# A change to a kernel

A Trainium2 kernel in Tile. Each change is traced through the code before it is run; then its result is given, and at the end why.

## The inputs

From the reference program:

~~~python
D_MODEL = 1024
BATCH = 1
SEQ = 1024
DEPTH = 1
CHUNK = 64
N_MEM = 256
N_MIXERS = 3
MIXER_W = D_MODEL
GDN_DK = 128
GDN_DV = 128
GDN_HEADS = MIXER_W // GDN_DV
GDN_KW = GDN_HEADS * GDN_DK
GDN_VW = GDN_HEADS * GDN_DV
GDN_QKV = 2 * GDN_KW + GDN_VW
CONV_K = 4
ML_DQK = 64
ML_DV = 128
ML_HEADS = MIXER_W // ML_DV
ML_KW = ML_HEADS * ML_DQK
ML_VW = ML_HEADS * ML_DV
SB_DH = 64
SB_HEADS = MIXER_W // SB_DH
SB_W = SB_HEADS * SB_DH
SB_BLOCK = 128
MEM_HEADS = 4
MEM_DH = 128
MEM_W = MEM_HEADS * MEM_DH
MIX_W = MIXER_W + MEM_W
GDN_IN = GDN_QKV + GDN_VW + 2 * GDN_HEADS + MEM_W
ML_IN = 2 * ML_KW + 2 * ML_VW + 2 * ML_HEADS + MEM_W
SB_IN = 3 * SB_W + MEM_W
D_FF = -(-8 * D_MODEL // (3 * 256)) * 256
N_GDN = (DEPTH + 2) // N_MIXERS
N_ML = (DEPTH + 1) // N_MIXERS
N_SB = DEPTH // N_MIXERS
EPS = 1e-6
kernel_name = "hybrid_gdn_mlstm_stickbreak_mem_trunk"
_drawn_inputs = setup_inputs
def setup_inputs(seed: int = 0) -> dict:
    key = jax.random.key(seed)
    ks = jax.random.split(key, 24)
    dt = jnp.exp(jax.random.uniform(ks[14], (N_GDN, GDN_HEADS), jnp.float32,
                                    minval=math.log(1e-3), maxval=math.log(1e-1)))
    return {
        "x": jax.random.normal(ks[0], (BATCH, SEQ, D_MODEL), jnp.float32),
        "mem": jax.random.normal(ks[1], (BATCH, N_MEM, D_MODEL), jnp.float32),
        "mem_norm": _gain(ks[2], (D_MODEL,)),
        "norm_pre_mix": _gain(ks[3], (DEPTH, D_MODEL)),
        "norm_post_mix": _gain(ks[4], (DEPTH, D_MODEL)),
        "norm_pre_ffn": _gain(ks[5], (DEPTH, D_MODEL)),
        "norm_post_ffn": _gain(ks[6], (DEPTH, D_MODEL)),
        "w_mem_kv": _w(ks[7], (DEPTH, D_MODEL, 2 * MEM_W), D_MODEL),
        "w_out": _w(ks[8], (DEPTH, MIX_W, D_MODEL), MIX_W),
        "w_ffn_in": _w(ks[9], (DEPTH, D_MODEL, 2 * D_FF), D_MODEL),
        "w_ffn_out": _w(ks[10], (DEPTH, D_FF, D_MODEL), D_FF),
        "gdn_w_in": _w(ks[11], (N_GDN, D_MODEL, GDN_IN), D_MODEL),
        "gdn_conv": _w(ks[12], (N_GDN, CONV_K, GDN_QKV), CONV_K),
        "gdn_a_log": jnp.log(jax.random.uniform(ks[13], (N_GDN, GDN_HEADS), jnp.float32, minval=1.0, maxval=16.0)),
        "gdn_dt_bias": dt + jnp.log(-jnp.expm1(-dt)),
        "gdn_out_norm": _gain(ks[15], (N_GDN, GDN_DV)),
        "ml_w_in": _w(ks[16], (N_ML, D_MODEL, ML_IN), D_MODEL),
        "ml_i_bias": 0.1 * jax.random.normal(ks[17], (N_ML, ML_HEADS), jnp.float32),
        "ml_f_bias": jax.random.uniform(ks[18], (N_ML, ML_HEADS), jnp.float32, minval=3.0, maxval=6.0),
        "ml_out_norm": _gain(ks[19], (N_ML, ML_DV)),
        "sb_w_in": _w(ks[20], (N_SB, D_MODEL, SB_IN), D_MODEL),
    }
def setup_inputs(seed=0):
    import zlib
    import numpy as np
    out = dict(_drawn_inputs(seed))
    spreads = {}
    factors = {'mem_norm': 8.0,
     'norm_post_mix': 3.5,
     'norm_pre_ffn': 3.261,
     'norm_post_ffn': 16.415,
     'gdn_out_norm': 20.37}
    for name, (base, spread) in spreads.items():
        noise = np.random.default_rng([zlib.crc32(name.encode()), seed]).standard_normal(out[name].shape)
        drawn = base * np.exp(spread * noise) if base else spread * noise
        out[name] = __import__('jax').numpy.asarray(drawn.astype(out[name].dtype))
    for name, factor in factors.items():
        out[name] = (out[name] * factor).astype(out[name].dtype)
    return out
~~~

## The kernel

This version passes the check below. Parts that the changes do not touch are left out, as marked.

~~~python
from contextlib import ExitStack
import numpy as np
import concourse.bass as bass
import concourse.tile as tile
from concourse import mybir
from concourse._compat import with_exitstack
F32 = mybir.dt.float32
F32R = mybir.dt.float32r
F16 = mybir.dt.float16
AF = mybir.ActivationFunctionType
ALU = mybir.AluOpType
AX = mybir.AxisListType
P = 128
S = 1024
D = 1024
NT = S // P
ND = D // P
H = 8
MH = 4
NM = 256
DFF = 2816
NF = DFF // P
HF = 512
EPS = 1e-6
# ... lines 25 to 31 stand in the diff
    nc = tc.nc
    PS = bass.MemoryType.PSUM
    const = ctx.enter_context(tc.tile_pool(name="const", bufs=1))
    ps = ctx.enter_context(tc.tile_pool(name="ps", bufs=1, space=PS))
    wp = ctx.enter_context(tc.tile_pool(name="wp", bufs=2))
    dram = ctx.enter_context(tc.tile_pool(name="dram", bufs=1, space=bass.MemoryType.DRAM))
    grow_d = dram.tile([H * NT, P], F32, name="grow_d")
    y_d = [dram.tile([P, S], F32, name=f"y_d{i}") for i in range(H + MH)]
    km_d = [dram.tile([P, NM], F32, name=f"km_d{i}") for i in range(MH)]
    vm_d = [dram.tile([P, HF], F32, name=f"vm_d{i}") for i in range(2)]
    h_d = [dram.tile([P, D], F32, name=f"h_d{i}") for i in range(NT)]
    def load_const(src, shape, dt, name):
        t = const.tile(shape, dt, name=name)
        nc.sync.dma_start(t, src)
        return t
    ident = load_const(a["ident"], [P, P], F32, "ident_sb")
    gcol = load_const(a["gcols"], [P, 3, ND], F32, "gcols_sb")
    epsc = const.tile([P, 8], F32, name="epsc")
# ... lines 50 to 56 stand in the diff
    small = ctx.enter_context(tc.tile_pool(name="small", bufs=2))
    def split(raw, shape, hitag, lotag, hb=None, lb=None, lo_eng=None):
        hi = wp.tile(shape, F32R, tag=hitag, name=hitag, bufs=hb)
        lo = wp.tile(shape, F32R, tag=lotag, name=lotag, bufs=lb)
        nc.scalar.copy(hi, raw)
        (lo_eng or nc.gpsimd).tensor_tensor(out=lo, in0=raw, in1=hi.bitcast(F32), op=ALU.subtract)
        return hi, lo
    def load_split(src, shape=(P, ND, P), zero_cols=None):
        raw = wp.tile(list(shape), F32, tag="raw", name="raw", bufs=2)
        if zero_cols is not None:
            nc.gpsimd.memset(raw, 0.0)
            nc.sync.dma_start(raw[:, :, :zero_cols], src)
        else:
            nc.sync.dma_start(raw, src)
        return split(raw, list(shape), "whi", "wlo", hb=3, lb=3)
    specs = [("ab", a["w_ab"])] + [("t", a["w_k"][i]) for i in range(MH)] + [("v", a["w_v"][i]) for i in range(ND // 2)]
    for h in range(H):
# ... lines 74 to 80 stand in the diff
    def next_w(idx=[0]):
        while len(wq) < min(idx[0] + 1 + AHEAD, len(specs)):
            kind, src = specs[len(wq)]
            wq.append(load_split(src, shape={"v": (P, 2, HF), "r": (P, D)}.get(kind, (P, ND, P)),
                                 zero_cols=16 if kind == "ab" else None))
        idx[0] += 1
        return wq[idx[0] - 1]
    def mm3(ps, whi, wlo, uhi, ulo, first, last):
        nc.tensor.matmul(ps, whi, uhi, start=first, stop=False)
# ... lines 90 to 107 stand in the diff
            w = nt * P
            nc.scalar.activation(hi_of(dt), pt[:, :w], AF.Copy, scale=g)
            nc.vector.scalar_tensor_tensor(out=lo_of(dt), in0=pt[:, :w], scalar=g,
                                           in1=hi_of(dt).bitcast(F32),
                                           op0=ALU.mult, op1=ALU.subtract)
    def rms_rows(src_tile, xn):
        junk = xp.tile([P, D], F32, tag="xj", name="xj")
        ss = small.tile([P, 1], F32, tag="ss", name="ss", bufs=6)
        nc.scalar.activation(junk, src_tile, AF.Square, accum_out=ss)
        rs = small.tile([P, 1], F32, tag="rstd", name="rstd", bufs=6)
        rstd_into(rs, ss, 1.0 / D, 1)
        nc.vector.tensor_scalar(out=xn, in0=src_tile, scalar1=rs, scalar2=None, op0=ALU.mult)
    for hf in range(2):
        xs = []
        for n in range(4):
            t = xp.tile([P, D], F32, tag="xin", name="xin", bufs=8)
            nc.sync.dma_start(t, a["x"][(hf * 4 + n) * P:(hf * 4 + n + 1) * P, :])
            rms_rows(t, t)
            xs.append(t)
        norm_transpose(xs, 0, lambda dt: uhi[hf][:, dt, :], lambda dt: ulo[hf][:, dt, :], 4)
    tri = load_const(a["tri"], [P, P], F32, "tri_sb")
    ident16 = load_const(a["ident16"], [P, P], F16, "ident16_sb")
    lvmask = load_const(a["lvmask"], [P, len(LEVELS), 64], F16, "lvmask_sb")
    mu = load_const(a["mu"], [P, P], F16, "mu_sb")
    convw = load_const(a["convw"], [P, 24, 4], F32, "convw_sb")
    onorm = load_const(a["onorm"], [P, 1], F32, "onorm_sb")
    alog = load_const(a["alog"].broadcast_to([P, H]), [P, H], F32, "alog_sb")
    dtb = load_const(a["dtb"].broadcast_to([P, H]), [P, H], F32, "dtb_sb")
    ones = const.tile([P, P], F32, name="ones_sb")
    nc.gpsimd.memset(ones, 1.0)
# ... lines 138 to 144 stand in the diff
            yield hf, pj
# ... lines 146 to 152 stand in the diff
    nc.vector.tensor_copy(ab, pab[:, :16 * NT].rearrange("p (n c) -> p c n", c=16))
    a_in = ab[:, 0:H, :]
    b_in = ab[:, H:2 * H, :]
    shp = [P, H, NT]
    def ct(name):
        return const.tile(shp, F32, name=name)
    def tmp(name):
        return xp.tile(shp, F32, tag=name, name=name, bufs=1)
    beta, neg_eg, eg_last, eg_tot, gc = ct("beta"), ct("neg_eg"), ct("eg_last"), ct("eg_tot"), ct("gc")
    t1 = tmp("t1")
    nc.scalar.activation(t1, b_in, AF.Exp, scale=-1.0)
    nc.vector.tensor_scalar(out=t1, in0=t1, scalar1=1.0, scalar2=None, op0=ALU.add)
    nc.vector.reciprocal(beta, t1)
# ... lines 166 to 169 left out
    nc.vector.scalar_tensor_tensor(out=na, in0=mx, scalar=-2.0, in1=adt, op0=ALU.mult, op1=ALU.add)
    nc.scalar.activation(e1, na, AF.Exp)
# ... lines 172 to 175 left out
    nc.vector.reciprocal(r1, d1)
    nc.vector.tensor_scalar(out=l1, in0=l1, scalar1=tiny, scalar2=None, op0=ALU.add)
    nc.vector.tensor_tensor(out=l1, in0=l1, in1=r1, op=ALU.mult)
    nc.vector.tensor_tensor(out=l1, in0=l1, in1=e1, op=ALU.mult)
    nc.vector.tensor_tensor(out=sp, in0=l1, in1=mx, op=ALU.add)
    ea = tmp("ea")
    nc.scalar.activation(ea[:, :, 0], alog, AF.Exp)
    nc.vector.tensor_scalar(out=ea[:, :, 1], in0=ea[:, :, 0], scalar1=-1.0, scalar2=None, op0=ALU.mult)
# ... lines 184 to 190 stand in the diff
    eg = tmp("eg")
    nc.scalar.activation(eg, gc, AF.Exp)
    nc.vector.tensor_scalar(out=neg_eg, in0=eg, scalar1=-1.0, scalar2=None, op0=ALU.mult)
    nc.scalar.activation(eg_tot.rearrange("p h n -> p (h n)"), pg[:, 64:128], AF.Exp)
    dl = tmp("dl")
# ... lines 196 to 202 stand in the diff
    nc.sync.dma_start(grow_d, grt)
    mp = xp
    mhi = mp.tile([P, ND, NM], F32R, name="mhi", bufs=1)
    mlo = mp.tile([P, ND, NM], F32R, name="mlo", bufs=1)
    ms = []
    for n in range(2):
        t = mp.tile([P, D], F32, tag="xin", name="min", bufs=8)
        nc.sync.dma_start(t, a["mem"][n * P:(n + 1) * P, :])
        rms_rows(t, t)
        ms.append(t)
# ... lines 213 to 225 stand in the diff
            dt = d2 * 2 + k
            for m in range(2):
                mh_ = mhi[:, dt, m * P:(m + 1) * P]
                ml_ = mlo[:, dt, m * P:(m + 1) * P]
                nc.tensor.matmul(pvm[m], mh_, whi[:, k, :], start=(dt == 0), stop=False)
                nc.tensor.matmul(pvm[m], mh_, wlo[:, k, :], start=False, stop=False)
                nc.tensor.matmul(pvm[m], ml_, whi[:, k, :], start=False, stop=(dt == ND - 1))
    for m in range(2):
        vm = mp.tile([P, HF], F32, tag="vm", name="vm")
        nc.vector.tensor_copy(vm, pvm[m])
        nc.sync.dma_start(vm_d[m], vm)
    s0.close()
    hp = s1.enter_context(tc.tile_pool(name="hp", bufs=1, side="right", reuse_waits="tile"))
    s1p = ExitStack()
    pp = s1p.enter_context(tc.tile_pool(name="pp", bufs=2, side="right", reuse_waits="tile"))
    C4 = 4
# ... lines 242 to 246 left out
    def u4(tag, bufs, dt=F32, name=None):
        return hp.tile([P, C4, P], dt, tag=tag, name=name or tag, bufs=bufs)
    def flat(t):
        return t.rearrange("p n c -> p (n c)")
    def b3(t):
        return t.rearrange("p (n c) -> p n c", c=P)
    def bc(col):
        return col.unsqueeze(2).broadcast_to([P, C4, P])
    def conv_silu(ct_i):
        cb = pp.tile([P, S + 4], F32, tag="cb", name="cb")
        nc.gpsimd.memset(cb[:, 0:4], 0.0)
        for hf, pj in proj():
            nc.scalar.copy(cb[:, 4 + hf * HF:4 + (hf + 1) * HF], pj)
        cv = pp.tile([P, NT, P], F32, tag="cv", name="cv", bufs=4)
        cf = flat(cv)
        w = convw[:, ct_i, :]
        nc.vector.tensor_scalar(out=cf, in0=cb[:, 4:], scalar1=w[:, 3:4], scalar2=None, op0=ALU.mult)
        for j in (2, 1, 0):
            nc.vector.scalar_tensor_tensor(out=cf, in0=cb[:, 1 + j:1 + j + S], scalar=w[:, j:j + 1],
                                           in1=cf, op0=ALU.mult, op1=ALU.add)
# ... lines 267 to 273 stand in the diff
    def sumsq(pt):
        ss = small.tile([P, C4], F32, tag="ss8", name="ss8", bufs=4)
        junk = u4("sq", 2, name="junk")
        for n in range(C4):
            nc.scalar.activation(junk[:, n, :], pt[:, n * P:(n + 1) * P], AF.Square, accum_out=ss[:, n:n + 1])
        return ss
    def p_k(h, st):
        st["kT"] = conv_silu(8 + h)
    def p_vq(h, st):
        st["vT"] = conv_silu(16 + h)
        st["qT"] = conv_silu(h)
    def p_z(h, st):
        zs = pp.tile([P, S], F32, tag="zs", name="zs")
# ... lines 287 to 299 stand in the diff
        kg = u4("kg", 3)
        nc.gpsimd.tensor_tensor(out=kg, in0=kh, in1=bc(eg_last[:, h, n0:n0 + C4]), op=ALU.mult)
        gr = u4("gr", 3)
        nc.sync.dma_start(flat(gr), grow_d[h * NT + n0:h * NT + n0 + C4, :].rearrange("n i -> (n i)")
                          .unsqueeze(0).broadcast_to([P, HF]))
        E = u4("E", 3)
        nc.gpsimd.tensor_tensor(out=E, in0=gr, in1=bc(gc[:, h, n0:n0 + C4]), op=ALU.subtract)
        nc.gpsimd.affine_select(out=E, in_=E, pattern=[[0, C4], [1, P]], compare_op=ALU.is_ge,
                                fill=-30000.0, base=0, channel_multiplier=-1)
# ... lines 309 to 315 stand in the diff
            nc.vector.scalar_tensor_tensor(out=at[:, n, :], in0=pkk[:, n * P:(n + 1) * P],
                                           scalar=beta[:, h, n0 + n:n0 + n + 1], in1=E[:, n, :],
                                           op0=ALU.mult, op1=ALU.mult)
        nc.gpsimd.affine_select(out=at, in_=at, pattern=[[0, C4], [1, P]], compare_op=ALU.not_equal,
                                fill=1.0, base=0, channel_multiplier=-1)
        ah = u4("ah", 2, F16)
        al = u4("al", 2, F16)
        nc.scalar.copy(flat(ah), flat(at))
        nc.gpsimd.tensor_tensor(out=flat(al), in0=flat(at), in1=flat(ah), op=ALU.subtract)
        st.update(khT=khT, kg=kg, gr=gr, E=E, ah=ah, al=al)
    def inverse(h, hf, hd, st):
        ah, al = st["ah"], st["al"]
# ... lines 328 to 334 stand in the diff
        for i, b in enumerate(LEVELS):
            def half(t, k):
# ... lines 337 to 343 stand in the diff
                out=Z.rearrange("p n (m two b) -> p n m two b", two=2, b=b)[:, :, :, 0, :],
                in0=pz[:, :C4 * 64].rearrange("p (n m b) -> p n m b", n=C4, b=b),
# ... lines 346 to 355 stand in the diff
                                    in1=half(T, 0), op=ALU.add)
# ... lines 357 to 374 stand in the diff
        st["uf"] = uf
    def vq(h, hf, hd, st):
        n0 = hf * C4
        pvt = transposes(hd["vT"][:, n0:n0 + C4, :], "pvt")
        vt = u4("vt", 2)
        nc.scalar.copy(flat(vt), pvt)
        qT = hd["qT"][:, n0:n0 + C4, :]
        pq = transposes(qT, "pq")
# ... lines 383 to 389 stand in the diff
        nc.gpsimd.tensor_tensor(out=gr, in0=qT, in1=gr, op=ALU.mult)
# ... lines 391 to 401 stand in the diff
                nc.tensor.matmul(pc[:, 0:P], khT[:, c, :], S0, start=True, stop=True)
                r = small.tile([P, P], F32, tag="r", name="r")
                nc.vector.scalar_tensor_tensor(out=r, in0=pc[:, 0:P], scalar=neg_eg[:, h, n:n + 1],
                                               in1=vt[:, c, :], op0=ALU.mult, op1=ALU.add)
            nc.tensor.matmul(pc[:, P:2 * P], uf[:, c, :], r, start=True, stop=True)
            vn = small.tile([P, P], F32, tag="vn", name="vn")
            nc.vector.tensor_scalar(out=vn, in0=pc[:, P:2 * P], scalar1=beta[:, h, n:n + 1],
                                    scalar2=None, op0=ALU.mult)
            if n < NT - 1:
                nc.tensor.matmul(pc[:, 2 * P:3 * P], kg[:, c, :], vn, start=True, stop=True)
                sn = small.tile([P, P], F32, tag="st", name="st", bufs=3)
                if n == 0:
                    nc.vector.tensor_copy(sn, pc[:, 2 * P:3 * P])
                else:
                    nc.vector.scalar_tensor_tensor(out=sn, in0=S0, scalar=eg_tot[:, h, n:n + 1],
                                                   in1=pc[:, 2 * P:3 * P], op0=ALU.mult, op1=ALU.add)
# ... lines 418 to 426 left out
    def post(h, hf, hd, st):
        rq, oss, os_ = st["rq"], st["oss"], st["os"]
        rq2 = small.tile([P, C4], F32, tag="rq2", name="rq2")
        nc.gpsimd.tensor_tensor(out=rq2, in0=rq, in1=rq, op=ALU.mult)
        nc.gpsimd.tensor_tensor(out=rq2, in0=rq2, in1=oss, op=ALU.mult)
        sc = small.tile([P, C4], F32, tag="sc", name="sc")
        rstd_into(sc, rq2, 1.0 / (128.0 * 128.0), C4)
        nc.gpsimd.tensor_tensor(out=sc, in0=sc, in1=rq, op=ALU.mult)
        nc.gpsimd.tensor_scalar(out=sc, in0=sc, scalar1=128.0 ** -0.5, scalar2=1.0, op0=ALU.mult, op1=ALU.mult)
        nc.gpsimd.tensor_tensor(out=os_, in0=os_, in1=bc(sc), op=ALU.mult)
        pyt = transposes(os_, "pyt")
        y = hd["zs"][:, hf * HF:(hf + 1) * HF]
        nc.vector.scalar_tensor_tensor(out=y, in0=pyt, scalar=onorm, in1=y, op0=ALU.mult, op1=ALU.mult)
        nc.sync.dma_start(y_d[h][:, hf * HF:(hf + 1) * HF], y)
    hd = [{} for _ in range(H)]
    st = [{} for _ in range(2 * H)]
    def stage(fn, u):
# ... lines 444 to 555 stand in the diff
        rstd_into(rs, ss, 1.0 / D, 1)
        return rs
    def post_mix(hf, acc):
# ... lines 559 to 568 stand in the diff
            nc.gpsimd.tensor_tensor(out=ss, in0=ss2[:, 0:1], in1=ss2[:, 1:2], op=ALU.add)
            rs = rstd1(ss)
            for d in range(2):
                ds_ = slice(d * HF, (d + 1) * HF)
                nc.vector.scalar_tensor_tensor(out=ht[:, ds_], in0=acc[n][d], scalar=rs, in1=grow[0][:, ds_],
                                               op0=ALU.mult, op1=ALU.mult)
# ... lines 575 to 581 stand in the diff
            xs.append(hn)
# ... lines 583 to 592 stand in the diff
            ws[k] = (next_w(), next_w())
# ... lines 594 to 601 stand in the diff
                    dt == 0, dt == ND - 1)
        sg = gp.tile([P, HF], F32, tag="sg", name="sg")
        nc.scalar.activation(sg, pg, AF.Silu)
        nc.vector.tensor_tensor(out=sg, in0=pu, in1=sg, op=ALU.mult)
# ... lines 606 to 617 stand in the diff
        for k in range(k0, k1):
            for hf in range(2):
                if (k, hf) not in done:
                    ffn_in(k, hf)
        for k in range(k0, k1):
            raw = wp.tile([P, D], F32, tag="raw", name="raw")
            nc.sync.dma_start(raw, a["w_ffn_out"][k * P:(k + 1) * P, :])
            wh = fp.tile([P, D], F32R, tag="woh", name="woh", bufs=3)
            wl = fp.tile([P, D], F32R, tag="wol", name="wol", bufs=3)
            nc.scalar.copy(wh, raw)
            nc.gpsimd.tensor_tensor(out=wl, in0=raw, in1=wh.bitcast(F32), op=ALU.subtract)
            wos[k] = (wh, wl)
# ... lines 630 to 636 stand in the diff
                    gh, gl = gts[k]
                    wh, wl = wos[k]
                    nc.tensor.matmul(acc[d], gh[:, ts_], wh[:, ds_], start=(k == k0), stop=False)
                    nc.tensor.matmul(acc[d], gh[:, ts_], wl[:, ds_], start=False, stop=False)
                    nc.tensor.matmul(acc[d], gl[:, ts_], wh[:, ds_], start=False, stop=(k == k1 - 1))
            for d in range(2):
                ds_ = slice(d * HF, (d + 1) * HF)
                if gi == 0:
                    nc.vector.tensor_copy(facc[n][:, ds_], acc[d])
                else:
                    nc.vector.tensor_tensor(out=facc[n][:, ds_], in0=acc[d], in1=facc[n][:, ds_], op=ALU.add)
            if last:
                hr = fp.tile([P, D], F32, tag="hr", name="hr")
                nc.sync.dma_start(hr, h_d[n])
                sq = fp.tile([P, D], mybir.dt.bfloat16, tag="fsq", name="fsq", bufs=1)
                ss = small.tile([P, 1], F32, tag="ss", name="ss", bufs=6)
                nc.scalar.activation(sq, facc[n], AF.Square, accum_out=ss)
                rs = small.tile([P, 1], F32, tag="rstd", name="rstd", bufs=6)
# ... lines 655 to 659 left out
def _layout(inp):
# ... lines 661 to 665 left out
    def tiles(w):
        k, n = w.shape
        return c(w.reshape(k // P, P, n // P, P).transpose(2, 1, 0, 3))
    w_in = g["gdn_w_in"][0]
    lv = np.zeros((P, len(LEVELS), 64), np.float16)
    for i, b in enumerate(LEVELS):
        ev = [cc for cc in range(P) if (cc // b) % 2 == 0]
        for j, cc in enumerate(ev):
# ... lines 674 to 677 left out
        mu[k, k + 1] = -1.0
    return {
        "x": c(g["x"][0]),
        "mem": c(g["mem"][0]),
        "w_in": np.concatenate([tiles(w_in[:, :4096]), tiles(w_in[:, 4112:])], axis=0),
# ... lines 683 to 689 stand in the diff
                   .reshape(3, ND, P).transpose(2, 0, 1)),
        "grows": np.stack([g["norm_post_mix"][0], g["norm_post_ffn"][0]]),
        "convw": c(g["gdn_conv"][0].reshape(4, 24, P).transpose(2, 1, 0)),
        "onorm": c(g["gdn_out_norm"][0].reshape(P, 1)),
        "alog": c(g["gdn_a_log"][0:1]),
        "dtb": c(g["gdn_dt_bias"][0:1]),
        "ident": np.eye(P, dtype=np.float32),
# ... lines 697 to 717 left out
~~~

## The check

Each version is built for the chip and then run in the instruction-level simulator with its race detector on. The run must end, and the outputs must be finite and agree with the reference within bounds. A version can fail by a data race, a semaphore race, a deadlock, NaN or inf, wrong values, a read of memory that it has not written, or a refusal by the build. The simulator fills memory that was never written with NaN and refuses most reads of bytes that still belong to an earlier tile. Tile gives a tile its slot at its first write; tiles of one tag take their slots in the order in which the code first writes them, while other ready work may be reordered; a deadlock over slots is found when the kernel is built.

## Change 1, to the kernel above

~~~diff
--- before.py
+++ after.py
@@ -25,7 +25,8 @@
 MEM_SCALE = 128 ** -0.5
 LEVELS = (2, 4, 8, 16, 32, 64)
 AHEAD = 2
-KORD = list(range(H + MH))
+HO = (1, 0)
+KPAIRS = (tuple(range(6)), (5, 0, 1, 2, 3, 4))
 GROUPS = ((0, 2), (2, 4), (4, 7), (7, 10), (10, 13), (13, 16), (16, 19), (19, 22))
 @with_exitstack
 def trunk_kernel(ctx: ExitStack, tc: tile.TileContext, a: dict, out: bass.AP):
@@ -50,7 +51,7 @@
     mhalf = const.tile([P, 8], F32, name="mhalf")
     nc.gpsimd.memset(mhalf, -0.5)
     def rstd_into(dst, ss, scale, w):
-        t = small.tile([P, 8], F32, tag="rs", name="rs", bufs=3)
+        t = small.tile([P, 8], F32, tag="rs", name="rs", bufs=8)
         nc.gpsimd.tensor_scalar(out=t[:, :w], in0=ss, scalar1=scale, scalar2=EPS,
                                 op0=ALU.mult, op1=ALU.add)
         nc.gpsimd.tensor_tensor(out=dst, in0=t[:, :w], in1=mhalf[:, :w], op=ALU.pow)
@@ -74,7 +75,7 @@
         specs += [("t", a["w_in"][c]) for c in (8 + h, 16 + h, h, 24 + h)]
     specs += [("t", a["w_in"][32 + i]) for i in range(MH)]
     for _ in range(2):
-        specs += [("r", a["w_out"][k * P:(k + 1) * P, :]) for k in KORD]
+        specs += [("v", a["w_out"][d, kp]) for d in range(2) for kp in KPAIRS[d]]
     for k in range(NF):
         specs += [("t", a["w_ffn_in"][k]), ("t", a["w_ffn_in"][NF + k])]
     wq = []
@@ -90,18 +91,17 @@
         nc.tensor.matmul(ps, whi, ulo, start=False, stop=False)
         nc.tensor.matmul(ps, wlo, uhi, start=False, stop=last)
     s1 = ExitStack()
-    up = s1.enter_context(tc.tile_pool(name="up", bufs=1))
+    s1u = ExitStack()
+    up = s1u.enter_context(tc.tile_pool(name="up", bufs=1))
     uhi = [up.tile([P, ND, HF], F32R, name=f"uhi{i}") for i in range(2)]
     ulo = [up.tile([P, ND, HF], F32R, name=f"ulo{i}") for i in range(2)]
-    def gbank(name):
-        return ps.tile([P, HF], F32, tag="g", name=name, bufs=6)
-    def pbank(name):
-        return ps.tile([P, HF], F32, tag="pj", name=name, bufs=2)
+    def bank(tag, name):
+        return ps.tile([P, HF], F32, tag=tag, name=name, bufs=2)
     s0 = ExitStack()
     xp = s0.enter_context(tc.tile_pool(name="xp", bufs=2, side="right"))
-    def norm_transpose(xn, gi, hi_of, lo_of, nt):
+    def norm_transpose(xn, gi, hi_of, lo_of, nt, tags=("ms", "iv", "sc")):
         for dt in range(ND):
-            pt = gbank("pt")
+            pt = bank(tags[dt % len(tags)], "pt")
             for n in range(nt):
                 nc.tensor.transpose(pt[:, n * P:(n + 1) * P], xn[n][:, dt * P:(dt + 1) * P], ident)
             g = gcol[:, gi, dt:dt + 1]
@@ -138,7 +138,7 @@
     def proj():
         whi, wlo = next_w()
         for hf in range(2):
-            pj = pbank("pj")
+            pj = bank("pj", "pj")
             for dt in range(ND):
                 mm3(pj, whi[:, dt, :], wlo[:, dt, :], uhi[hf][:, dt, :], ulo[hf][:, dt, :],
                     dt == 0, dt == ND - 1)
@@ -146,7 +146,7 @@
     ab_c = xp.tile([16, S], F32, tag="abc", name="abc", bufs=1)
     for hf, pj in proj():
         nc.scalar.copy(ab_c[:, hf * HF:(hf + 1) * HF], pj[:16, :])
-    pab = gbank("pab")
+    pab = bank("ms", "pab")
     for n in range(NT):
         nc.tensor.transpose(pab[:, n * 16:(n + 1) * 16], ab_c[:, n * P:(n + 1) * P], ident[:16, :16])
     ab = xp.tile([P, 16, NT], F32, tag="abt", name="abt", bufs=1)
@@ -184,7 +184,7 @@
     gg = tmp("gg")
     nc.vector.tensor_tensor(out=gg, in0=sp, in1=ea[:, :, 1:2].broadcast_to(shp), op=ALU.mult)
     ggf = gg.rearrange("p h n -> p (h n)")
-    pg = gbank("pg")
+    pg = bank("ms", "pg")
     nc.tensor.matmul(pg[:, 0:64], tri, ggf, start=True, stop=True)
     nc.tensor.matmul(pg[:, 64:128], ones, ggf, start=True, stop=True)
     nc.vector.tensor_copy(gc.rearrange("p h n -> p (h n)"), pg[:, 0:64])
@@ -196,7 +196,7 @@
     nc.vector.tensor_tensor(out=dl.rearrange("p h n -> p (h n)"), in0=pg[:, 64:128],
                             in1=gc.rearrange("p h n -> p (h n)"), op=ALU.subtract)
     nc.scalar.activation(eg_last, dl, AF.Exp)
-    pgt = gbank("pgt")
+    pgt = bank("ms", "pgt")
     nc.tensor.transpose(pgt[:64, :P], gc.rearrange("p h n -> p (h n)"), ident)
     grt = xp.tile([64, P], F32, tag="grt", name="grt", bufs=1)
     nc.vector.tensor_copy(grt, pgt[:64, :P])
@@ -213,13 +213,13 @@
     norm_transpose(ms, 1, lambda dt: mhi[:, dt, :], lambda dt: mlo[:, dt, :], 2)
     for hm in range(MH):
         whi, wlo = next_w()
-        pk = gbank("pkm")
+        pk = bank("iv", "pkm")
         for dt in range(ND):
             mm3(pk[:, :NM], whi[:, dt, :], wlo[:, dt, :], mhi[:, dt, :], mlo[:, dt, :], dt == 0, dt == ND - 1)
         km = mp.tile([P, NM], F32, tag="km", name="km")
         nc.vector.tensor_copy(km, pk[:, :NM])
         nc.sync.dma_start(km_d[hm], km)
-    pvm = [gbank(f"pvm{i}") for i in range(2)]
+    pvm = [bank("sc", f"pvm{i}") for i in range(2)]
     for d2 in range(ND // 2):
         whi, wlo = next_w()
         for k in range(2):
@@ -267,7 +267,7 @@
         nc.scalar.activation(cf, cf, AF.Silu)
         return cv
     def transposes(src, name):
-        pt = gbank(name)
+        pt = bank("ms", name)
         for n in range(C4):
             nc.tensor.transpose(pt[:, n * P:(n + 1) * P], src[:, n, :], ident)
         return pt
@@ -287,13 +287,17 @@
         for hf, pj in proj():
             nc.scalar.activation(zs[:, hf * HF:(hf + 1) * HF], pj, AF.Silu)
         st["zs"] = zs
+    def k_norm(h, hf, hd, st):
+        pk = transposes(hd["kT"][:, hf * C4:(hf + 1) * C4, :], "pk")
+        kh = u4("kh", 2)
+        nc.scalar.copy(flat(kh), pk)
+        rk = small.tile([P, C4], F32, tag="rk", name="rk")
+        rstd_into(rk, sumsq(pk), 1.0, C4)
+        nc.vector.tensor_tensor(out=kh, in0=kh, in1=bc(rk), op=ALU.mult)
+        st["kh"] = kh
     def k_chain(h, hf, hd, st):
         n0 = hf * C4
-        pk = transposes(hd["kT"][:, n0:n0 + C4, :], "pk")
-        rk = small.tile([P, C4], F32, tag="rk", name="rk")
-        rstd_into(rk, sumsq(pk), 1.0, C4)
-        kh = u4("kh", 1)
-        nc.vector.tensor_tensor(out=kh, in0=b3(pk), in1=bc(rk), op=ALU.mult)
+        kh = st["kh"]
         khT = u4("khT", 3)
         pkt = transposes(kh, "pkt")
         nc.scalar.copy(flat(khT), pkt)
@@ -309,7 +313,7 @@
         nc.scalar.activation(flat(E), flat(E), AF.Exp)
         nc.scalar.activation(flat(gr), flat(gr), AF.Exp)
         at = u4("sq", 2, name="at")
-        pkk = gbank("pkk")
+        pkk = bank("ms", "pkk")
         for n in range(C4):
             nc.tensor.matmul(pkk[:, n * P:(n + 1) * P], khT[:, n, :], khT[:, n, :], start=True, stop=True)
         for n in range(C4):
@@ -328,7 +332,7 @@
         U = u4("U", 2, F16)
         T = u4("T", 2, F16)
         nc.vector.tensor_tensor(out=U, in0=ah, in1=mu.unsqueeze(1).broadcast_to([P, C4, P]), op=ALU.mult)
-        ptt = gbank("ptt").bitcast(F16)
+        ptt = bank("iv", "ptt").bitcast(F16)
         for n in range(C4):
             nc.tensor.transpose(ptt[:, n * P:(n + 1) * P], U[:, n, :], ident16)
         nc.scalar.copy(flat(T), ptt[:, :HF])
@@ -337,7 +341,7 @@
                 v = flat(t) if len(t.shape) == 3 else t
                 return v.rearrange("p (m two b) -> p m two b", two=2, b=b)[:, :, k, :]
             Z = zt[i]
-            pz = gbank("pz")
+            pz = bank("iv", "pz")
             for n in range(C4):
                 nc.tensor.matmul(pz[:, n * 64:(n + 1) * 64], ah[:, n, :], half(T[:, n, :], 0), start=True, stop=True)
             nc.vector.tensor_tensor(
@@ -346,10 +350,10 @@
                 in1=lvmask[:, i, :].rearrange("p (m b) -> p m b", b=b).unsqueeze(1)
                 .broadcast_to([P, C4, 64 // b, b]),
                 op=ALU.mult)
-            pT = gbank("pT")
+            pT = bank("iv", "pT")
             for n in range(C4):
                 nc.tensor.matmul(pT[:, n * 64:(n + 1) * 64], U[:, n, :], half(Z[:, n, :], 0), start=True, stop=True)
-            pU = gbank("pU")
+            pU = bank("iv", "pU")
             for n in range(C4):
                 nc.tensor.matmul(pU[:, n * 64:(n + 1) * 64], Z[:, n, :], half(U[:, n, :], 1), start=True, stop=True)
             nc.vector.tensor_tensor(out=half(T, 0), in0=pT[:, :C4 * 64].rearrange("p (m b) -> p m b", b=b),
@@ -357,18 +361,18 @@
             nc.vector.tensor_tensor(out=half(U, 1), in0=pU[:, :C4 * 64].rearrange("p (m b) -> p m b", b=b),
                                     in1=half(U, 1), op=ALU.add)
         e16 = u4("e16", 1, F16)
-        pe = gbank("pe")
+        pe = bank("iv", "pe")
         for n in range(C4):
             nc.tensor.matmul(pe[:, n * P:(n + 1) * P], ah[:, n, :], T[:, n, :], start=True, stop=False)
             nc.tensor.matmul(pe[:, n * P:(n + 1) * P], al[:, n, :], T[:, n, :], start=False, stop=True)
         nc.vector.tensor_tensor(out=e16, in0=ident.unsqueeze(1).broadcast_to([P, C4, P]), in1=b3(pe), op=ALU.subtract)
         v1 = u4("v1", 1, F16)
-        pv = gbank("pv")
+        pv = bank("iv", "pv")
         for n in range(C4):
             nc.tensor.matmul(pv[:, n * P:(n + 1) * P], e16[:, n, :], U[:, n, :], start=True, stop=True)
         nc.vector.tensor_tensor(out=v1, in0=b3(pv), in1=U, op=ALU.add)
         uf = u4("uf", 2)
-        pv = gbank("pv2")
+        pv = bank("iv", "pv2")
         for n in range(C4):
             nc.tensor.matmul(pv[:, n * P:(n + 1) * P], e16[:, n, :], v1[:, n, :], start=True, stop=True)
         nc.vector.tensor_tensor(out=uf, in0=b3(pv), in1=U, op=ALU.add)
@@ -383,7 +387,7 @@
         rq = small.tile([P, C4], F32, tag="rq", name="rq", bufs=4)
         rstd_into(rq, sumsq(pq), 1.0, C4)
         khT, E, gr = st["khT"], st["E"], st["gr"]
-        pqk = gbank("pqk")
+        pqk = bank("ms", "pqk")
         for n in range(C4):
             nc.tensor.matmul(pqk[:, n * P:(n + 1) * P], khT[:, n, :], qT[:, n, :], start=True, stop=True)
         nc.vector.tensor_tensor(out=E, in0=b3(pqk), in1=E, op=ALU.mult)
@@ -391,11 +395,11 @@
         st.update(vt=vt, rq=rq)
     def scan(h, hf, hd, st):
         khT, E, gr, kg, uf, vt = (st[k] for k in ("khT", "E", "gr", "kg", "uf", "vt"))
-        po = gbank("po")
+        po = bank("sc", "po")
         for c in range(C4):
             n = hf * C4 + c
             S0 = hd.get("S")
-            pc = gbank("pc")
+            pc = bank("sc", "pc")
             if n == 0:
                 r = vt[:, 0, :]
             else:
@@ -444,112 +448,134 @@
         if 0 <= u < 2 * H:
             fn(u // 2, u % 2, hd[u // 2], st[u])
     p_k(0, hd[0])
+    stage(k_norm, 0)
     for i in range(2 * H + 4):
         stage(scan, i - 2)
-        stage(post, i - 3)
         stage(inverse, i - 1)
         if i % 2 == 0 and i // 2 < H:
             p_vq(i // 2, hd[i // 2])
+        stage(k_chain, i)
+        stage(post, i - 3)
         stage(vq, i - 1)
-        stage(k_chain, i)
+        if i % 2 == 0:
+            stage(k_norm, i + 1)
         if i % 2 == 1 and i // 2 < H:
             p_z(i // 2, hd[i // 2])
             if i // 2 + 1 < H:
                 p_k(i // 2 + 1, hd[i // 2 + 1])
-    s1p.close()
-    s1m = ExitStack()
-    mp = s1m.enter_context(tc.tile_pool(name="mp", bufs=1, side="right", reuse_waits="tile"))
+            stage(k_norm, i + 1)
     def mem_q(hm):
-        kvr = mp.tile([P, 2 * NM], F32, tag="kvr", name="kvr")
+        kvr = hp.tile([P, 2 * NM], F32, tag="vt", name="kvr", bufs=2)
         nc.sync.dma_start(kvr[:, :NM], km_d[hm])
         for m in range(2):
             nc.sync.dma_start(kvr[:, NM + m * P:NM + (m + 1) * P], vm_d[m][:, hm * P:(hm + 1) * P])
-        kvh = mp.tile([P, 2 * NM], F32R, tag="kvh", name="kvh")
-        kvl = mp.tile([P, 2 * NM], F32R, tag="kvl", name="kvl")
+        kvh = hp.tile([P, 2 * NM], F32R, tag="kvh", name="kvh")
+        kvl = hp.tile([P, 2 * NM], F32R, tag="kvl", name="kvl")
         nc.scalar.copy(kvh, kvr)
         nc.vector.tensor_tensor(out=kvl, in0=kvr, in1=kvh.bitcast(F32), op=ALU.subtract)
+        qh = pp.tile([P, S], F32R, tag="cv", name="qh", bufs=4)
+        ql = pp.tile([P, S + 4], F32R, tag="cb", name="ql")
         for hf, pj in proj():
-            qh = mp.tile([P, HF], F32R, tag="qh", name="qh", bufs=2)
-            ql = mp.tile([P, HF], F32R, tag="ql", name="ql", bufs=2)
-            nc.scalar.copy(qh, pj)
-            nc.vector.tensor_tensor(out=ql, in0=pj, in1=qh.bitcast(F32), op=ALU.subtract)
-            yield hm, hf, qh, ql, kvh, kvl
-    def mem_attn(hm, hf, qh, ql, kvh, kvl):
-        pth = mp.tile([P, 2, HF], F32R, tag="pth", name="pth", bufs=2)
-        ptl = mp.tile([P, 2, HF], F32R, tag="ptl", name="ptl", bufs=2)
-        for n2 in range(2):
-            psc = gbank("psc")
-            for j in range(2):
-                t0 = (n2 * 2 + j) * P
-                o = psc[:, j * NM:(j + 1) * NM]
-                nc.tensor.matmul(o, qh[:, t0:t0 + P], kvh[:, :NM], start=True, stop=False)
-                nc.tensor.matmul(o, qh[:, t0:t0 + P], kvl[:, :NM], start=False, stop=False)
-                nc.tensor.matmul(o, ql[:, t0:t0 + P], kvh[:, :NM], start=False, stop=True)
-            mx2 = small.tile([P, 2], F32, tag="mx2", name="mx2")
-            nc.vector.tensor_reduce(out=mx2, in_=psc.rearrange("p (j m) -> p j m", j=2), axis=AX.X, op=ALU.max)
-            nb = small.tile([P, 2], F32, tag="nb", name="nb")
-            nc.vector.tensor_scalar(out=nb, in0=mx2, scalar1=-MEM_SCALE, scalar2=None, op0=ALU.mult)
-            pr = mp.tile([P, 2, NM], F32, tag="pr", name="pr", bufs=2)
-            sm = small.tile([P, 2], F32, tag="sm", name="sm")
-            for j in range(2):
-                nc.scalar.activation(pr[:, j, :], psc[:, j * NM:(j + 1) * NM], AF.Exp,
-                                     bias=nb[:, j:j + 1], scale=MEM_SCALE, accum_out=sm[:, j:j + 1])
-            rc = small.tile([P, 2], F32, tag="rc", name="rc")
-            nc.vector.reciprocal(rc, sm)
-            ptp = gbank("ptp").rearrange("p (m n c) -> p m n c", m=2, n=2)
-            for j in range(2):
-                nc.vector.tensor_scalar(out=pr[:, j, :], in0=pr[:, j, :], scalar1=rc[:, j:j + 1],
-                                        scalar2=None, op0=ALU.mult)
-                for m in range(2):
-                    nc.tensor.transpose(ptp[:, m, j, :], pr[:, j, m * P:(m + 1) * P], ident)
-            ts_ = slice(n2 * 2 * P, (n2 + 1) * 2 * P)
-            nc.scalar.copy(pth[:, :, ts_], ptp.rearrange("p m n c -> p m (n c)"))
-            nc.vector.tensor_tensor(out=ptl[:, :, ts_], in0=ptp.rearrange("p m n c -> p m (n c)"),
-                                    in1=pth[:, :, ts_].bitcast(F32), op=ALU.subtract)
-        return hm, hf, kvh, kvl, pth, ptl
-    def mem_pv(hm, hf, kvh, kvl, pth, ptl):
-        py = gbank("pym")
+            hs = slice(hf * HF, (hf + 1) * HF)
+            nc.scalar.copy(qh[:, hs], pj)
+            nc.vector.tensor_tensor(out=ql[:, hs], in0=pj, in1=qh[:, hs].bitcast(F32), op=ALU.subtract)
+        return hm, qh, ql, kvh, kvl
+    def mem_scores(hf, n2, hm, qh, ql, kvh, kvl):
+        psc = bank("ms", "psc")
+        for j in range(2):
+            t0 = (hf * 4 + n2 * 2 + j) * P
+            o = psc[:, j * NM:(j + 1) * NM]
+            nc.tensor.matmul(o, qh[:, t0:t0 + P], kvh[:, :NM], start=True, stop=False)
+            nc.tensor.matmul(o, qh[:, t0:t0 + P], kvl[:, :NM], start=False, stop=False)
+            nc.tensor.matmul(o, ql[:, t0:t0 + P], kvh[:, :NM], start=False, stop=True)
+        mx2 = small.tile([P, 2], F32, tag="mx2", name="mx2")
+        nc.vector.tensor_reduce(out=mx2, in_=psc.rearrange("p (j m) -> p j m", j=2), axis=AX.X, op=ALU.max)
+        nb = small.tile([P, 2], F32, tag="nb", name="nb")
+        nc.vector.tensor_scalar(out=nb, in0=mx2, scalar1=-MEM_SCALE, scalar2=None, op0=ALU.mult)
+        pr = hp.tile([P, 2, NM], F32, tag="E", name="pr", bufs=3)
+        sm = small.tile([P, 2], F32, tag="sm", name="sm")
+        for j in range(2):
+            nc.scalar.activation(pr[:, j, :], psc[:, j * NM:(j + 1) * NM], AF.Exp,
+                                 bias=nb[:, j:j + 1], scale=MEM_SCALE, accum_out=sm[:, j:j + 1])
+        rc = small.tile([P, 2], F32, tag="rc", name="rc")
+        nc.vector.reciprocal(rc, sm)
+        for j in range(2):
+            nc.vector.tensor_scalar(out=pr[:, j, :], in0=pr[:, j, :], scalar1=rc[:, j:j + 1],
+                                    scalar2=None, op0=ALU.mult)
+        return pr
+    def mem_pt(n2, pr, pth, ptl):
+        ptp = bank("iv", "ptp").rearrange("p (m n c) -> p m n c", m=2, n=2)
+        for j in range(2):
+            for m in range(2):
+                nc.tensor.transpose(ptp[:, m, j, :], pr[:, j, m * P:(m + 1) * P], ident)
+        ts_ = slice(n2 * 2 * P, (n2 + 1) * 2 * P)
+        for m in range(2):
+            src = ptp[:, m].rearrange("p n c -> p (n c)")
+            nc.scalar.copy(pth[m][:, ts_], src)
+            nc.vector.tensor_tensor(out=ptl[m][:, ts_], in0=src, in1=pth[m][:, ts_].bitcast(F32), op=ALU.subtract)
+    def mem_pv(hf, hm, kvh, kvl, pth, ptl):
+        py = bank("iv", "pym")
         for m in range(2):
             c0 = NM + m * P
-            mm3(py, kvh[:, c0:c0 + P], kvl[:, c0:c0 + P], pth[:, m, :], ptl[:, m, :], m == 0, m == 1)
-        ym = mp.tile([P, HF], F32, tag="pr", name="ym", bufs=2)
+            mm3(py, kvh[:, c0:c0 + P], kvl[:, c0:c0 + P], pth[m], ptl[m], m == 0, m == 1)
+        ym = hp.tile([P, HF], F32, tag="os", name="ym", bufs=2)
         nc.vector.tensor_copy(ym, py)
         nc.sync.dma_start(y_d[H + hm][:, hf * HF:(hf + 1) * HF], ym)
-    for hm in range(MH):
-        for args in mem_q(hm):
-            mem_pv(*mem_attn(*args))
-    s1m.close()
-    s1.close()
-    bp = ctx.enter_context(tc.tile_pool(name="bp", bufs=1, reuse_waits="tile"))
-    gp = ctx.enter_context(tc.tile_pool(name="gp", bufs=2, reuse_waits="tile"))
-    grow = []
-    for i in range(2):
-        t = const.tile([P, D], F32, name=f"grow{i}")
+    def mem_units():
+        for hm in range(MH):
+            cur = mem_q(hm)
+            for hf in HO:
+                tiles = {}
+                for n2 in range(2):
+                    yield hf, n2, cur, tiles
+    pend = []
+    def mem_finish():
+        hf, n2, cur, tiles, pr = pend.pop(0)
+        if n2 == 0:
+            tiles["h"] = [hp.tile([P, HF], F32R, tag="khT", name="pth", bufs=3) for _ in range(2)]
+            tiles["l"] = [hp.tile([P, HF], F32R, tag="kg", name="ptl", bufs=3) for _ in range(2)]
+        mem_pt(n2, pr, tiles["h"], tiles["l"])
+        if n2 == 1:
+            mem_pv(hf, cur[0], cur[3], cur[4], tiles["h"], tiles["l"])
+    for hf, n2, cur, tiles in mem_units():
+        pend.append((hf, n2, cur, tiles, mem_scores(hf, n2, *cur)))
+        if len(pend) > 1:
+            mem_finish()
+    mem_finish()
+    s1u.close()
+    s2y = ExitStack()
+    yp = s2y.enter_context(tc.tile_pool(name="yp", bufs=12, reuse_waits="tile"))
+    def load_row(pool, i):
+        t = pool.tile([P, D], F32, name=f"grow{i}", bufs=1)
         nc.sync.dma_start(t, a["grows"][i:i + 1, :].broadcast_to([P, D]))
-        grow.append(t)
-    uhi = [bp.tile([P, ND, HF], F32R, name=f"u2hi{i}") for i in range(2)]
-    ulo = [bp.tile([P, ND, HF], F32R, name=f"u2lo{i}") for i in range(2)]
-    s2 = ExitStack()
-    yp = s2.enter_context(tc.tile_pool(name="yp", bufs=2, side="right", reuse_waits="tile"))
-    xp = yp
+        return t
     def out_proj(hf):
-        acc = [[(pbank if n == 0 else gbank)(f"acc{n}_{d}") for d in range(2)] for n in range(4)]
-        for ki, k in enumerate(KORD):
-            yr = yp.tile([P, HF], F32, tag="yr", name="yr", bufs=3)
-            nc.sync.dma_start(yr, y_d[k][:, hf * HF:(hf + 1) * HF])
-            yh = yp.tile([P, HF], F32R, tag="yh", name="yh", bufs=3)
-            yl = yp.tile([P, HF], F32R, tag="yl", name="yl", bufs=3)
-            nc.scalar.copy(yh, yr)
-            nc.vector.tensor_tensor(out=yl, in0=yr, in1=yh.bitcast(F32), op=ALU.subtract)
-            whi, wlo = next_w()
+        ys = {}
+        acc = [[None, None] for _ in range(4)]
+        for d in range(2):
             for n in range(4):
-                ts_ = slice(n * P, (n + 1) * P)
-                for d in range(2):
-                    ds_ = slice(d * HF, (d + 1) * HF)
-                    o = acc[n][d]
-                    nc.tensor.matmul(o, yh[:, ts_], whi[:, ds_], start=(ki == 0), stop=False)
-                    nc.tensor.matmul(o, yh[:, ts_], wlo[:, ds_], start=False, stop=False)
-                    nc.tensor.matmul(o, yl[:, ts_], whi[:, ds_], start=False, stop=(ki == len(KORD) - 1))
+                acc[n][d] = bank(("pj", "ms", "sc", "iv")[n // 2 * 2 + d], f"acc{n}_{d}")
+            for ki, kp in enumerate(KPAIRS[d]):
+                whi, wlo = next_w()
+                for j in ((0, 1), (1, 0))[d]:
+                    k = 2 * kp + j
+                    if k not in ys:
+                        yr = yp.tile([P, HF], F32, tag="yr", name="yr", bufs=3)
+                        nc.sync.dma_start(yr, y_d[k][:, hf * HF:(hf + 1) * HF])
+                        yh = yp.tile([P, HF], F32R, tag="yh", name="yh")
+                        yl = yp.tile([P, HF], F32R, tag="yl", name="yl")
+                        nc.scalar.copy(yh, yr)
+                        nc.vector.tensor_tensor(out=yl, in0=yr, in1=yh.bitcast(F32), op=ALU.subtract)
+                        ys[k] = yh, yl
+                    yh, yl = ys[k]
+                    first = ki == 0 and j == d
+                    last = ki == len(KPAIRS[d]) - 1 and j == 1 - d
+                    for n in range(4):
+                        ts_ = slice(n * P, (n + 1) * P)
+                        o = acc[n][d]
+                        nc.tensor.matmul(o, yh[:, ts_], whi[:, j, :], start=first, stop=False)
+                        nc.tensor.matmul(o, yh[:, ts_], wlo[:, j, :], start=False, stop=False)
+                        nc.tensor.matmul(o, yl[:, ts_], whi[:, j, :], start=False, stop=last)
         return acc
     def rstd1(ss):
         rs = small.tile([P, 1], F32, tag="rstd", name="rstd", bufs=6)
@@ -559,10 +585,10 @@
         xs = []
         for n in range(4):
             tn = hf * 4 + n
-            ht = yp.tile([P, D], F32, tag="ht", name="ht", bufs=2)
-            xr = yp.tile([P, D], F32, tag="xr", name="xr", bufs=2)
+            ht = pt_.tile([P, D], F32, tag="ht", name="ht", bufs=2)
+            xr = pt_.tile([P, D], F32, tag="xr", name="xr", bufs=2)
             nc.sync.dma_start(xr, a["x"][tn * P:(tn + 1) * P, :])
-            ss2 = small.tile([P, 2], F32, tag="ss2", name="ss2", bufs=4)
+            ss2 = small.tile([P, 2], F32, tag="ss2", name="ss2", bufs=6)
             for d in range(2):
                 nc.scalar.activation(ht[:, d * HF:(d + 1) * HF], acc[n][d], AF.Square, accum_out=ss2[:, d:d + 1])
             ss = small.tile([P, 1], F32, tag="ss", name="ss", bufs=6)
@@ -575,7 +601,7 @@
             nc.vector.tensor_tensor(out=ht, in0=ht, in1=xr, op=ALU.add)
             nc.sync.dma_start(h_d[tn], ht)
             ss = small.tile([P, 1], F32, tag="ss", name="ss", bufs=6)
-            hn = yp.tile([P, D], F32, tag="hn", name="hn", bufs=8)
+            hn = pt_.tile([P, D], F32, tag="hn", name="hn", bufs=5)
             nc.scalar.activation(hn, ht, AF.Square, accum_out=ss)
             rs = rstd1(ss)
             nc.scalar.activation(hn, ht, AF.Copy, scale=rs)
@@ -583,10 +609,21 @@
         return xs
     def to_u2(hf, xs):
         norm_transpose(xs, 2, lambda dt: uhi[hf][:, dt, :], lambda dt: ulo[hf][:, dt, :], 4)
-    xs0 = post_mix(0, out_proj(0))
-    acc1 = out_proj(1)
-    to_u2(0, xs0)
-    xs1 = post_mix(1, acc1)
+    acc0 = out_proj(HO[0])
+    s1p.close()
+    s1.close()
+    bp = ctx.enter_context(tc.tile_pool(name="bp", bufs=1, side="right", reuse_waits="tile"))
+    uhi = [bp.tile([P, ND, HF], F32R, name=f"u2hi{i}") for i in range(2)]
+    ulo = [bp.tile([P, ND, HF], F32R, name=f"u2lo{i}") for i in range(2)]
+    s2 = ExitStack()
+    pt_ = s2.enter_context(tc.tile_pool(name="pt", bufs=2, side="right", reuse_waits="tile"))
+    grow = [load_row(pt_, 0)]
+    xs0 = post_mix(HO[0], acc0)
+    acc1 = out_proj(HO[1])
+    to_u2(HO[0], xs0)
+    s2y.close()
+    gp = ctx.enter_context(tc.tile_pool(name="gp", bufs=2, reuse_waits="tile"))
+    xs1 = post_mix(HO[1], acc1)
     gts, ws = {}, {}
     def ffn_in(k, hf):
         if k not in ws:
@@ -594,8 +631,8 @@
             gts[k] = (gp.tile([P, S], F32R, tag="gh", name="gh", bufs=3),
                       gp.tile([P, S], F32R, tag="gl", name="gl", bufs=3))
         gh, gl = gts[k]
-        pg = (pbank, gbank)[hf]("pg_")
-        pu = (pbank, gbank)[hf]("pu_")
+        pg = bank(("sc", "pj")[hf], "pg_")
+        pu = bank(("sc", "pj")[hf], "pu_")
         for pp_, w in zip((pg, pu), ws[k]):
             for dt in range(ND):
                 mm3(pp_, w[0][:, dt, :], w[1][:, dt, :], uhi[hf][:, dt, :], ulo[hf][:, dt, :],
@@ -606,12 +643,12 @@
         hs = slice(hf * HF, (hf + 1) * HF)
         nc.scalar.copy(gh[:, hs], sg)
         nc.vector.tensor_tensor(out=gl[:, hs], in0=sg, in1=gh[:, hs].bitcast(F32), op=ALU.subtract)
-    ffn_in(0, 0)
-    ffn_in(1, 0)
-    to_u2(1, xs1)
+    ffn_in(0, HO[0])
+    to_u2(HO[1], xs1)
     s2.close()
-    done = {(0, 0), (1, 0)}
+    done = {(0, HO[0])}
     fp = ctx.enter_context(tc.tile_pool(name="fp", bufs=2, side="right", reuse_waits="tile"))
+    grow.append(load_row(fp, 1))
     facc = [fp.tile([P, D], F32, name=f"facc{n}", bufs=1) for n in range(NT)]
     for gi, (k0, k1) in enumerate(GROUPS):
         wos = {}
@@ -630,7 +667,7 @@
         last = gi == len(GROUPS) - 1
         for n in range(NT):
             ts_ = slice(n * P, (n + 1) * P)
-            acc = [gbank(f"fo{d}") for d in range(2)]
+            acc = [bank(("ms", "iv")[d], f"fo{d}") for d in range(2)]
             for k in range(k0, k1):
                 for d in range(2):
                     ds_ = slice(d * HF, (d + 1) * HF)
@@ -683,7 +720,7 @@
         "w_ab": c(w_in[:, 4096:4112].reshape(ND, P, 16).transpose(1, 0, 2)),
         "w_k": tiles(g["w_mem_kv"][0][:, :512]),
         "w_v": c(g["w_mem_kv"][0][:, 512:].reshape(ND // 2, 2, P, HF).transpose(0, 2, 1, 3)),
-        "w_out": c(g["w_out"][0]),
+        "w_out": c(g["w_out"][0].reshape(6, 2, P, 2, HF).transpose(3, 0, 2, 1, 4)),
         "w_ffn_in": tiles(g["w_ffn_in"][0]),
         "w_ffn_out": c(g["w_ffn_out"][0]),
         "gcols": c(np.stack([g["norm_pre_mix"][0], g["mem_norm"], g["norm_pre_ffn"][0]])
~~~

### Trace

**Step 1. Hunks in order.**
- `KORD` gives way to `HO = (1, 0)` and `KPAIRS`. The scratch tag `rs` goes from 3 to 8 slots.
- `specs` for `w_out` become kind "v" `[P, 2, HF]`, in order d, then kp.
- Pool `up` moves to its own stack `s1u`. PSUM tags g (6) and pj (2) become pj, ms, iv, sc, two slots each.
- `norm_transpose` takes its banks in rotation from `("ms", "iv", "sc")`.
- The set-up banks, `transposes`, `inverse`, `vq` and `scan` are retagged. `k_norm` is split off `k_chain`, and the stage order changes.
- The memory attention is rewritten over `hp` and `pp` slots, with a one-deep queue `pend`.
- `out_proj` runs d outermost and keeps 12 `yh`/`yl` pairs.
- `post_mix` moves to pool `pt_`: `hn` goes from 8 to 5 slots, `ss2` from 4 to 6.
- The tail reorders pools and halves. The FFN banks are retagged, and the `w_out` layout is changed.

**Step 2. Is the new w_out layout the one read?** `reshape(6, 2, P, 2, HF)` has axes kp, j, p, d, column. `transpose(3, 0, 2, 1, 4)` gives d, kp, p, j, column. `a["w_out"][d, kp]` is therefore `[P, 2, HF]`, and `whi[:, j, :]` is row block 2·kp+j, columns of half d. Specs order: d=0 kp 0..5, then d=1 kp 5,0..4, twice. `out_proj` calls `next_w()` in the same order. They agree.

**Step 3. Are the accumulation flags right?** For d=0, j runs 0,1: `first` at ki=0, j=0, and `last` at ki=5, j=1. For d=1, j runs 1,0: `first` at j=1 (`j == d`), and `last` at ki=5, j=0. Each bank holds one group at full width, so one start per bank clears no other group's bits. The sums cover k=0..11 both times. Correct.

**Step 4. PSUM count.** Four tags of two slots make 8 banks of 2 KiB, which is what the Trainium skill's PSUM page gives. `scan` holds `po` in one sc slot and passes `pc` through the other: `pc` for chunk c+1 waits for chunk c's reads, and nothing of tag sc stands between. `pvm` takes both sc slots after the last normalising use. In `inverse`, `pT` and `pU` hold both iv slots; the next `pz` waits for the read of `pT`. All of these drain.

**Step 5. k_norm timing.** `stage(k_norm, 0)` comes before the loop. In trip i=0, `k_chain(0)` reads `st["kh"]`, then `k_norm(1)` runs. In trip i=1, `k_chain(1)` runs, then `p_k(1)`, then `k_norm(2)`, which needs head 1's `kT`: written just above. Last: at i=15, `k_norm(16)` is cut by `0 <= u < 2 * H`. Tag `kh` has 2 slots. At i=0, `post` and `vq` have units below zero, so nothing runs. `kh` is copied from `pk` and then scaled, which keeps the same value.

**Step 6. Memory attention slots.** Does `kvh`, with the single slot of `hp`, close a cycle? `mem_q(1)` writes a new `kvh` while the last unit of head 0 is still in `pend`; its `mem_pv` comes later in the code. That `mem_pv` needs tags iv, khT, kg and os. `mem_q(1)` and the next `mem_scores` use raw, whi, wlo, vt, kvh, kvl, cv, cb, pj, ms, E and the small statistics. No tag is shared, so the older unit can run first and release `kvh`. Pairs `pth` need 2 of 3 khT slots; the next pair waits for the previous `mem_pv`, already earlier in code. `pr` uses E with at most two alive. This drains.

`t0 = (hf * 4 + n2 * 2 + j) * P` matches the full-width `qh`; `ts_` matches the half-width `pth`. `ql` is S+4 wide but only 0..S-1 is read.

**Step 7. The middle of the tail, slots by hand.** Order in code: `xs0 = post_mix(HO[0], acc0)`, `acc1 = out_proj(HO[1])`, `to_u2(HO[0], xs0)`, `post_mix(HO[1], acc1)`.
- `xs0` keeps 4 `hn` tiles alive until all eight dt rounds of `to_u2(HO[0])` have read them. One of 5 slots is free.
- `acc1` fills all eight banks: n=0,1 in pj (d=0) and ms (d=1); n=2,3 in sc (d=0) and iv (d=1).
- `to_u2` needs ms for dt=0, iv for dt=1, sc for dt=2.

So an iv bank must come from `acc1[2][1]` or `acc1[3][1]`, read only by the later `post_mix`. Does that get so far?

**Step 8. Second post_mix by hand.** n=0: `ht` and `ss2` are written, `acc1[0]` is read, `hn` takes slot 5, and both `ss` and both `rstd` tiles are written. One pj and one ms bank are freed, so dt=0 can run.

n=1: `ht` takes its second slot, the first `ss` is written, `acc1[1]` is read and freed. Then `nc.scalar.activation(hn, ht, AF.Square, accum_out=ss)` needs a sixth `hn` tile. It waits for one of the `xs0` tiles, and so does the first write of the second `ss` of n=1, which is the same instruction.

n=2: `ht` can take n=0's slot, and the Squares into `ss2` can run. The final read of `acc1[2][d]` needs `scalar=rs`, which comes from `ss`, written by `nc.gpsimd.tensor_tensor(out=ss, in0=ss2[:, 0:1], in1=ss2[:, 1:2], op=ALU.add)`. That `ss` is of tag "ss", after n=1's second `ss` in the code. Tiles of one tag are first written in code order, so it cannot come first, even with free slots among its 6. Tags `rs` and `rstd` carry the same order.

**Step 9. Does another path free an iv bank?** n=3 lies behind n=2 in the same tags and needs n=1's `ht` slot, which is held until `hn` of n=1 has been computed. The iv slots have no other holder. The cycle: `hn` of n=1 → `xs0` release → transposes at dt=1 → iv bank → scaled read of `acc1[2]` → `ss` of n=2 → second `ss` of n=1 → `hn` of n=1. With the old `bufs=8`, both `xs` sets fit and the edge to `xs0` did not exist.

**Step 10. Remaining places.** `yh`/`yl` of the second `out_proj` reuse slots released by finished groups. `ffn_in(0, HO[0])` uses sc for hf=1 and pj for hf=0, two slots each, for `pg_` and `pu_`. `done` matches it. `grow[1]` is loaded in `fp` before the last group uses it. Closing `s2y` while right-side pools stay open concerns the other side. The space total cannot be formed, since lines 242 to 246 are left out. New operands: GpSimd touches no PSUM in the changed lines, and each VectorE operation added has at most one PSUM tensor input.

**Step 11. Weighing.** The one fault found is the slot cycle of steps 7 to 9, between five `hn` slots, the banks held by `acc1`, and the order within tag `ss`. It rests on the first-write order being strict even where slots are free. Were that looser, n=2 would release its banks and the transposes would go on. As the rule is stated, the cycle should stand on every schedule, and the build should report a deadlock before any value is computed.

Verdict before the run: it deadlocks (chance of passing: 36 in 100).

### Result

The version deadlocked.

~~~text
DeadlockException: Deadlock detected!
Tile pt_9363 (needed by I-9364, InstMatmult from kernel.py::106) is waiting for a slot of tag 'iv' of pool 'ps' (bufs=2); all of that tag's slots are held by acc2_1_9174, acc3_1_9175.
Tile pt_9370 (needed by I-9371, InstMatmult from kernel.py::106) is waiting for a slot of tag 'sc' of pool 'ps' (bufs=2); all of that tag's slots are held by acc2_0_8918, acc3_0_8919.
Tile whi_9520 (needed by I-9522, InstTensorCopy from kernel.py::62) is waiting for a slot of tag 'whi' (without tag= or offset=, a tile's tag is its name) of pool 'wp' (bufs=3); all of that tag's slots are held by whi_9298, whi_9328, whi_9514.
Tile pg__9775 (needed by I-9777, InstMatmult from kernel.py::90) is waiting for a slot of tag 'pj' of pool 'ps' (bufs=2); all of that tag's slots are held by pg__9526, pu__9527.
Tile hn_9457 (needed by I-9458, InstActivation from kernel.py::605) is waiting for a slot of tag 'hn' (without tag= or offset=, a tile's tag is its name) of pool 'pt' (bufs=5); all of that tag's slots are held by hn_8837, hn_8861, hn_8885, hn_8909, hn_9433.
Tile ht_9488 (needed by I-9492, InstActivation from kernel.py::593) is waiting for a slot of tag 'ht' (without tag= or offset=, a tile's tag is its name) of pool 'pt' (bufs=2); all of that tag's slots are held by ht_9440, ht_9464.
Tile pt_9623 (needed by I-9624, InstMatmult from kernel.py::106) is waiting for a slot of tag 'ms' of pool 'ps' (bufs=2); all of that tag's slots are held by pt_9581, pt_9602.
Tile raw_9712 (needed by I-9713, InstDMACopy from kernel.py::71) is waiting for a slot of tag 'raw' (without tag= or offset=, a tile's tag is its name) of pool 'wp' (bufs=2); all of that tag's slots are held by raw_9518, raw_9706.
If the tiles on a line above must be live at the same time, raise bufs= for their tag or give some of them another tag.
  line 752, in kernel: nc = build(arrays)
  line 746, in build: with tile.TileContext(nc) as tc:
~~~

## Trying a fix

Steps 7 to 9 found it: pt_9363 waits for iv, held by acc2_1_9174 and acc3_1_9175, while hn_9457 waits for xs0's four tiles. The first to_u2 must use pj and ms, freed by acc1[0] and acc1[1]; this adds no SBUF.

~~~diff
--- before.py
+++ after.py
@@ -608,6 +608,6 @@
             xs.append(hn)
         return xs
-    def to_u2(hf, xs):
-        norm_transpose(xs, 2, lambda dt: uhi[hf][:, dt, :], lambda dt: ulo[hf][:, dt, :], 4)
+    def to_u2(hf, xs, tags=("ms", "iv", "sc")):
+        norm_transpose(xs, 2, lambda dt: uhi[hf][:, dt, :], lambda dt: ulo[hf][:, dt, :], 4, tags)
     acc0 = out_proj(HO[0])
     s1p.close()
@@ -621,5 +621,5 @@
     xs0 = post_mix(HO[0], acc0)
     acc1 = out_proj(HO[1])
-    to_u2(HO[0], xs0)
+    to_u2(HO[0], xs0, ("pj", "ms"))
     s2y.close()
     gp = ctx.enter_context(tc.tile_pool(name="gp", bufs=2, reuse_waits="tile"))
~~~

In the second post_mix, n=0 frees one pj and one ms bank with the fifth hn slot, and n=1 frees the others before its hn. All eight rounds can then run and release xs0. pg_ and the second to_u2 come later in tags pj and ms, so they cannot take those banks first. No buffer is added. The risk is a fault in space, ordering or values that the build never reached. Chance of passing: 85 in 100.

The patched version passed the check.

The run confirms that moving the first `to_u2` to pj and ms cures the fault; it does not show both tags to be needed, and the patched version was not run on a chip. "must use pj and ms" is false: n=0 of the second `post_mix` frees a bank of each, so either tag alone breaks this cycle. "waits for xs0's four tiles" is too: one released tile is enough. Given up is the three-tag rotation there, and pj's `pg_` now queues behind these transposes.

## Why change 1 failed

The rule that decides it comes from the check's description: a tile takes its slot at its first write, and tiles of one tag are first written in code order. The order within tag `ss` is therefore an edge even with slots free, though this link is likely rather than shown. Before the change, `bufs=8` on `hn` let both halves' tiles be live at once, so draining the accumulators never waited for the first `to_u2`.

On a chip. The build stops while the instructions are being ordered, so no program exists and nothing reaches a chip.

The trace in hindsight. Steps 7 to 9 decided it, and they hold. Step 10 has the FFN banks the wrong way round: `("sc", "pj")[hf]` gives sc for hf=0 and pj for hf=1, so `ffn_in(0, HO[0])` takes its two banks from pj. In the failing version that slip does not touch the cycle; for the patch it matters, since pj is now shared with the first `to_u2`, whose banks come earlier in code order. The result settles the doubt in step 11 as far as the outcome goes, though the `ss` link is inferred, since no line of the message names that tag. Step 10 left the space total open because of left-out lines, and passed over closing `s2y` with only a remark about sides. The patched version keeps both and passes.

To carry over. When slots are cut and PSUM banks are split by tag, take each transpose placed between an accumulation and its drain, and check that its bank tag is freed by a drain step that does not need the buffers the transpose must release. Count the code order of first writes within any tag, such as `ss`, as an edge, even where slots are free.
